# A change to a kernel

A Trainium2 kernel in raw Bass. Each change is traced through the code before it is run; then its result is given, and at the end why.

## The inputs

From the reference program:

~~~python
D_MODEL = 1024
BATCH = 1
SEQ = 512
DEPTH = 2
GRID_W = 64
CTX_LEN = 256
N_MIXERS = 2
NORM_EPS = 1e-6
MLA_HEADS = 8
QK_NOPE = 128
QK_ROPE = 64
V_DIM = 128
Q_LORA = 256
KV_LORA = 128
MLA_WIDTH = MLA_HEADS * V_DIM
MLA_IN_WIDTH = Q_LORA + KV_LORA + QK_ROPE + MLA_WIDTH
ROPE_AXIS_DIM = QK_ROPE // 2
ROPE_THETA = 10000.0
Q_BLOCK = 128
FOURIER_WIDTH = D_MODEL
FOURIER_GROUPS = 8
FOURIER_GROUP_DIM = FOURIER_WIDTH // FOURIER_GROUPS
N_MLA_LAYERS = (DEPTH + 1) // 2
N_FOURIER_LAYERS = DEPTH // 2
ADA_STD = 0.5 * D_MODEL ** -0.5
DEPTH_2 = 1
MOBA_HEADS = 8
MOBA_HEAD_DIM = 64
MOBA_BLOCK = 256
MOBA_TOPK = 3
MOBA_Q_CHUNK = 32
GLA_HEADS = 4
GLA_DK = D_MODEL // 2 // GLA_HEADS
GLA_DV = D_MODEL // GLA_HEADS
GLA_GATE_RANK = 16
GLA_GATE_TAU = 16.0
GLA_CHUNK = 64
T5_BUCKETS = 32
T5_MAX_DIST = 128
D_FF = 4 * D_MODEL
EPS = 1e-6
MOBA_WIDTH = MOBA_HEADS * MOBA_HEAD_DIM
GLA_K_WIDTH = GLA_HEADS * GLA_DK
GLA_V_WIDTH = GLA_HEADS * GLA_DV
D_IN = sum(IN_SPLIT_SIZES)
def setup_inputs(seed=0):
    out = dict(first_inputs(seed))
    for name, value in second_inputs(seed + 1).items():
        if name != "x":
            out[name + "_2"] = value
    return out
def setup_inputs(seed=0):
    import zlib
    import numpy as np
    out = dict(_drawn_inputs(seed))
    spreads = {}
    factors = {'ctx': 7.263,
     'norm_g': 8.0,
     'b_ada': 3.451,
     'mla_g_qa': 8.0,
     'mla_g_kva': 8.0,
     'moba_q_norm_g_2': 8.0,
     'moba_k_norm_g_2': 8.0,
     'gla_gate_bias_2': 4.037,
     'gla_out_norm_g_2': 3.493,
     't5_bias_2': 3.232}
    for name, (base, spread) in spreads.items():
        noise = np.random.default_rng([zlib.crc32(name.encode()), seed]).standard_normal(out[name].shape)
        drawn = base * np.exp(spread * noise) if base else spread * noise
        out[name] = jnp.asarray(drawn.astype(out[name].dtype))
    for name, factor in factors.items():
        out[name] = (out[name] * factor).astype(out[name].dtype)
    return out
~~~

## The kernel

This version passes the check below. Parts that the changes do not touch are left out, as marked.

~~~python
import math
from contextlib import ExitStack
import numpy as np
import concourse.bass as bass
from concourse import mybir
P = 128
T = 512
TC = 256
TK = T + TC
D = 1024
KC = D // P
TT = T // P
EPS = 1e-6
NEG = -1e30
# ... lines 15 to 20 left out
GRID_W = 64
GROUP = 128
HALF = T // 2
MH = 8
MD = 64
BUCKETS = 32
MAX_DIST = 128
TOEP = T + P
# ... lines 29 to 35 left out
A0, G1, HD, MO, FG, FZ, FO, MV, MK, MS, BM, GK, GG, BG, WO, FF = (
# ... lines 37 to 43 left out
def shape_constants():
# ... lines 45 to 53 left out
    row = np.repeat(np.arange(T // GRID_W), GRID_W).astype(np.float32)
    col = np.tile(np.arange(GRID_W), T // GRID_W).astype(np.float32)
    cos, sin = [], []
    for pos in (row, col):
# ... lines 58 to 72 left out
    d = T - 1 - np.arange(TOEP)
    exact = BUCKETS // 2
    large = exact + (np.log(np.maximum(d, 1).astype(np.float32) / np.float32(exact))
                     / np.float32(math.log(MAX_DIST / exact)) * np.float32(BUCKETS - exact)).astype(np.int32)
    bucket = np.where(d < exact, np.maximum(d, 0), np.minimum(large, BUCKETS - 1))
    out["bucket_hot"] = ((np.arange(BUCKETS)[:, None] == bucket[None, :]) & (d >= 0)).astype(np.float32)
    out["mask_row"] = np.tile(np.where(d >= 0, 0.0, NEG).astype(np.float32), (P, 1))
# ... lines 80 to 82 left out
        self.sem, self.base, self.k = sem, 0, 0
# ... lines 84 to 92 left out
def build(nc, d):
# ... lines 94 to 98 left out
    with ctx:
        KB = 1024
        BASE = 16512
        def at(name, kb, shape, dt=f32):
            return nc.alloc_sbuf_tensor_at(name, shape, dt, offset=BASE + int(kb * KB))
        def sem(name):
            return ctx.enter_context(nc.semaphore(name))
# ... lines 106 to 115 left out
        IDENT = at("ident", 152, [P, P])
        WT, KS = at("token_sums", 152.5, [P, 8, 2]), at("mk_head_sums", 152.5625, [P, TT, MH])
        WM, RT, EW = at("token_mix", 152.6875, [P, TT]), at("token_rstd", 152.71875, [P, TT]), at("token_eps", 152.75, [P, TT])
        QR = at("mq_rstd", 152.8125, [P, 4, TT, 2])
        ONES = at("ones", 153, [P, P])
# ... lines 121 to 125 left out
        CACT = at("c_act", 154.5625, [P, KC, 2])
# ... lines 127 to 134 left out
        RS = at("rstd", 156, [P, T])
        ACC = at("sq_sum", 158, [P, T])
        SQ = at("squares", 160, [P, 2, T])
        E = at("stage", 164, [P, 2, T])
# ... lines 139 to 162 stand in the diff
        RQ = at("cq_rstd", 146, [P, T])
        RKV = at("ckv_rstd", 140, [P, TK])
        CQH, CQL = at("cq_hi", 168, [P, 2, T], f32r), at("cq_lo", 172, [P, 2, T], f32r)
        CKH, CKL = at("ckv_hi", 176, [P, TK], f32r), at("ckv_lo", 179, [P, TK], f32r)
# ... lines 167 to 185 left out
        def m_slot(q):
            return slice(P * (q * (q + 1) // 2), P * ((q + 1) * (q + 2) // 2))
        BIAS = at("toeplitz_bias", 120, [P, MH, T])
# ... lines 189 to 227 left out
        PB = ctx.enter_context(nc.psum_tensor("psum", [P, 8 * T], f32))
        def bank(b, n=T, o=0):
            return PB[:, b * T + o:b * T + o + n]
# ... lines 231 to 242 left out
        def f(ap):
            return ap.bitcast(f32)
        raw_full = [sem(f"raw_full{s}") for s in range(2)]
        hi_done = sem("w_hi_done")
        lo_done = sem("w_lo_done")
        tile_done = sem("tile_done")
# ... lines 249 to 254 left out
        s_t5 = sem("t5_loaded")
        s_adaw = [sem("ada_loaded0"), sem("ada_loaded1")]
        ones_set = sem("ones_set")
        cols_t = sem("cols_transposed")
        cols_done = sem("cols_done")
        cact_done = sem("c_act_done")
# ... lines 261 to 271 stand in the diff
        bias_row = sem("bias_row_done")
        bias_out = sem("bias_stored")
        link_s = sem("vector_steps")
# ... lines 275 to 286 left out
        HALVES = (slice(0, HALF), slice(HALF, T))
# ... lines 288 to 324 left out
        toep = nc.dram_tensor("bias_scratch", (MH, P, TOEP), f32)
# ... lines 326 to 330 left out
        def tile_no(t0, i, j, per=4):
            return t0 + j if i is None else per * i + (t0 + j)
        def u_stage(c):
# ... lines 334 to 342 stand in the diff
            return AACC[(0, 1, 2, 0, 0, 2, 0, 1)[r]][:]
        def ada_source(r):
            return AD[0] if r == 0 else AL4 if r == 4 else AB[(r + 1) % 2]
# ... lines 346 to 352 left out
        def unit_out(j, u):
            if u == TURNED:
                return PB[:, 2 * T:2 * T + TK]
# ... lines 356 to 364 left out
        K_GAIN = slice(ROW["k_norm"], ROW["k_norm"] + 1)
# ... lines 366 to 374 left out
        def _(sp):
            def ada_weights(q):
                return d["w_ada"][q // 6, :, (q % 6) * T:(q % 6 + 1) * T].rearrange("(k p) n -> p k n", p=P)
            sp.dma_start(IDENT[:], d["identity"]).then_inc(s_const, 16)
            for n in range(2):
# ... lines 380 to 391 stand in the diff
                sp.dma_start(RAW[:, j % 2, :].rearrange("p (k n) -> p k n", k=k), src.rearrange("(k p) n -> p k n", p=P))\
                    .then_inc(raw_full[j % 2], 16)
            def key_rope_tile():
                sp.wait_ge(lo_done, 2)
                cols = RAW[:, 1, :].rearrange("p (k n) -> p k n", k=KC)
                src = d["mla_w_in"][:, 3 * P:3 * P + ROPE].rearrange("(k p) n -> p k n", p=P)
                sp.dma_start(cols[:, :, 0:ROPE], src).then_inc(kv_raw[1], 16)
                sp.dma_start(cols[:, :, ROPE:P], src).then_inc(raw_full[1], 16)
            def load(t0, n, w, c0):
                if n == 1:
                    for j in range(4):
                        load_tile(t0, None, j, w[:, c0 + j * P:c0 + (j + 1) * P], KC)
                else:
                    with sp.Fori(0, n) as i:
                        for j in range(4):
                            load_tile(t0, i, j, w[:, bass.ds(4 * P * i + (c0 + j * P), P)], KC)
# ... lines 408 to 423 stand in the diff
            sp.wait_ge(x_t, KC)
# ... lines 425 to 431 stand in the diff
            gate_tile(3)
            sp.wait_ge(tile_done, 4)
            gate_load(2)
# ... lines 435 to 439 left out
            def head_weights(h):
                sp.wait_ge(lo_done, HD + h - 1)
# ... lines 442 to 451 left out
            def out_tile(j):
                load_tile(MO + j - j % 4, None, j % 4, d["mla_w_out"][:, j * P:(j + 1) * P], KC)
# ... lines 454 to 473 left out
            mw, kw, vw = MH * MD, GH * DK, GH * DV
            sp.wait_ge(f_lo, KC)
            sp.wait_ge(bias_out, 16)
            sp.dma_start(BIAS[:], bass.AP(toep, P - 1, [[TOEP - 1, P], [P * TOEP, MH], [1, T]])).then_inc(s_bias, 16)
            for t0, c0 in ((MV, 2 * mw), (MK, mw)):
                for j in range(4):
                    load_tile(t0, None, j, w[2 * P * j:2 * P * (j + 1), c0:c0 + T], 2)
            gates = 3 * mw + 2 * kw + vw + RANK + vw
            for n in range(12):
                c0 = P * n if n < 4 else gates + P * (n - 4)
                load_tile(MS + n - n % 4, None, n % 4, w[:, c0:c0 + P], KC)
            for j in range(4):
                load_tile(BM, None, j, d["w_branch_moba_2"][:, 2 * P * j:2 * P * (j + 1)], 4)
            sp.wait_ge(o_lo, HEADS + MH)
# ... lines 488 to 492 left out
            with sp.Fori(0, 2) as i:
                for j in range(4):
                    load_tile(GK, i, j, w[:, bass.ds(2 * P * i + (3 * mw + kw * (j // 2) + P * (j % 2)), P)], KC, 12)
                for j in range(4):
                    load_tile(GK + 4, i, j, w[:, bass.ds(2 * DV * i + (3 * mw + 2 * kw + P * j), P)], KC, 12)
                for j in range(4):
                    load_tile(GK + 8, i, j, w[:, bass.ds(2 * DV * i + (low + RANK + P * j), P)], KC, 12)
# ... lines 500 to 502 left out
            def quarter(i):
                for b in range(8):
                    c = slice(D * 3 + P * b, D * 3 + P * (b + 1)) if i is None else bass.ds(D * i + P * b, P)
                    load_tile(FF + 48 * (i is None) + (b // 4) * 4, i, b % 4, d["w_up_2"][:, c], KC, 16)
                for b in range(8):
                    r = slice(D * 3, D * 4) if i is None else bass.ds(D * i, D)
                    load_tile(FF + 48 * (i is None) + 8 + (b // 4) * 4, i, b % 4, d["w_down_2"][r, P * b:P * (b + 1)], KC, 16)
# ... lines 510 to 513 left out
            for m in range(2 * TT):
                sp.wait_ge(out_c, m + 1)
                half = slice((m // TT) * T, (m // TT + 1) * T)
                sp.dma_start(d["out"][(m % TT) * P:(m % TT + 1) * P, half], OUT[:, m % TT, half]).then_inc(out_s, 16)
            sp.wait_ge(out_s, 16 * 2 * TT)
        @block.gpsimd
        def _(pool):
            def split_lo(t0, i, j, per=4):
                pool.wait_ge(hi_done, tile_no(t0 + 1, i, j, per))
                pool.tensor_tensor(WL[:, j, :], RAW[:, j % 2, :], f(WH[:, j, :]), ALU.subtract).then_inc(lo_done, 1)
# ... lines 524 to 527 left out
            def add_square(n, c, slot):
                pool.wait_ge(norm["sq"], so_far(n, "sq") + c + 1)
                pool.wait_ge(norm["acc"], so_far(n, "acc") + c + 2)
                pool.tensor_tensor(ACC[:], ACC[:], SQ[:, slot, :], ALU.add).then_inc(norm["acc"], 1)
# ... lines 532 to 538 left out
            def head_lo(h):
                pool.wait_ge(hi_done, HD + h + 1)
                pool.tensor_tensor(WL[:, h % 4, 0:768], RAW[:, h % 2, 0:768], f(WH[:, h % 4, 0:768]), ALU.subtract).then_inc(lo_done, 1)
# ... lines 542 to 546 left out
            def add_half_square(n, cols):
                pool.wait_ge(norm["sq"], n + 1)
                pool.wait_ge(norm["acc"], n + 2)
                pool.tensor_tensor(ACC[:, cols], ACC[:, cols], SQ[:, n % 2, cols], ALU.add).then_inc(norm["acc"], 1)
# ... lines 551 to 567 left out
            pool.wait_ge(ada_mm, ADA0 + 8)
            clear_sum(1)
            pool.memset(ACC2[:], 0.0).then_inc(s2_acc, 1)
            with pool.Fori(0, 2) as i:
                for j in range(4):
# ... lines 573 to 575 left out
                    pool.tensor_tensor(ACC2[:], ACC2[:], E[:, j % 2, :], ALU.add).then_inc(s2_acc, 1)
# ... lines 577 to 613 left out
        def _(act):
            def split_hi(t0, i, j, per=4):
                act.wait_ge(raw_full[j % 2], raw_count(t0, i, j, per))
                act.activation(WH[:, j, :], RAW[:, j % 2, :], ACT.Copy).then_inc(hi_done, 1)
# ... lines 618 to 626 left out
            def x_copy(c):
                act.wait_ge(x_t, c + 1)
                act.activation(HT[:, c, :], bank(c % 6), ACT.Copy).then_inc(x_copied, 1)
            for c in range(4):
                x_copy(c)
# ... lines 632 to 639 stand in the diff
            act.wait_ge(s_x[1], 16)
            for m in range(TT):
                if m >= 1:
                    act.wait_ge(row_ss, m)
                act.activation(JUNK[:], XTOK[:, m, :], ACT.Square, accum_out=RSC[:, m:m + 1]).then_inc(row_ss, 1)
# ... lines 645 to 668 stand in the diff
                act.activation(JUNK[:], CTOK[:, m, :], ACT.Square, accum_out=RSC[:, TT + m:TT + m + 1]).then_inc(row_ss, 1)
            act.wait_ge(row_ss, 7)
# ... lines 671 to 677 stand in the diff
            act.wait_ge(kv_raw[1], 16)
            split_hi(A0, None, 3)
            for c in range(KC):
                act.wait_ge(u0_e, KC + c + 1)
                act.activation(UCH[:, c, :], E[:, c % 2, 0:TC], ACT.Copy).then_inc(u0_hi, 1)
            for j in range(4):
# ... lines 684 to 687 left out
                elif j == 2:
# ... lines 689 to 695 left out
                split_hi(G1, None, j)
# ... lines 697 to 706 left out
            for r in range(7):
                act.wait_ge(tile_done, G1 + r + 1)
                act.activation(SG[:, r, :], bank(r % 4), ACT.Silu)
                if r < 4:
                    split_hi(G1 + 4, None, r)
# ... lines 712 to 717 left out
                elif r == 3:
                    act.wait_ge(a_n, 2)
                    act.activation(CQH[:], CQ[:], ACT.Copy).then_inc(a_hi, 1)
                elif r == 4:
                    act.wait_ge(a_n, 3)
                    act.activation(CKH[:], CK[:], ACT.Copy).then_inc(a_hi, 1)
            def unit(j, u):
                par, out = j % 2, unit_out(j, u)
                if u == ROPED:
                    act.wait_ge(un_e, j // 2 + 1)
                    rows = slice(ROPE * par, ROPE * (par + 1))
# ... lines 729 to 733 left out
                elif u == NOPED:
                    act.activation(QNH[:, par, :], out, ACT.Copy).then_inc(un_hi, 1)
                elif u == K_LAT:
                    act.activation(KNH[par][:, TC:TK], out, ACT.Copy).then_inc(un_hi, 1)
                elif u == K_CTX:
# ... lines 739 to 741 left out
            def exps(j, q):
                n = 4 * j + q
                act.wait_ge(s_max, n + 1)
                act.activation(PA[:, q % 2, :], PB[:, (4 + 2 * (q % 2)) * T:(4 + 2 * (q % 2)) * T + TK], ACT.Exp,
                               bias=NMAX[:, q % 2:q % 2 + 1], accum_out=PSUM_[:, q % 2:q % 2 + 1]).then_inc(s_exp, 1)
            def turned(j, q):
                n = 4 * j + q
                act.wait_ge(t_mm, n + 1)
                act.activation(PTH[:, :, q * P:(q + 1) * P], PB[:, 2 * T:2 * T + TK].rearrange("p (k n) -> p k n", n=P),
# ... lines 751 to 841 left out
            with act.Fori(0, 2) as i:
# ... lines 843 to 850 left out
                def a_in(j):
                    act.wait_ge(d_mm, 4 * i + (j + 1))
                    act.activation(AH[:, j % 2, :], PB[:, 4 * T:6 * T], ACT.Copy).then_inc(d_hi, 1)
# ... lines 854 to 997 left out
            with act.Fori(0, 2) as i:
# ... lines 999 to 1050 left out
                def out_gate(j):
                    act.wait_ge(tile_done, tile_no(GK + 9, i, j, 12))
                    act.activation(SG[:, 4 * i + j, :], bank(gate_out_bank(j)), ACT.Silu).then_inc(y_s, 1)
                    split_hi(GK + 12, i, j, 12)
# ... lines 1055 to 1081 left out
            with act.Fori(0, 2) as i:
                for j in range(4):
                    act.wait_ge(tile_done, tile_no(GG + 1, i, j))
                    act.activation(GSIG[:, 4 * i + j, :], bank(4 + j), ACT.Sigmoid).then_inc(gg_s, 1)
                    split_hi(GG + 4, i, j)
            with act.Fori(0, 2) as i:
                for j in range(4):
                    c = 4 * i + j
                    act.wait_ge(tile_done, tile_no(BG + 1, i, j))
                    split_hi(BG + 4, i, j)
                    act.wait_ge(x_e, c + 1)
                    act.activation(UH[:, c, :], E[:, j % 2, :], ACT.Copy).then_inc(x_hi, 1)
            with act.Fori(0, 2) as i:
                for j in range(4):
# ... lines 1096 to 1101 left out
                    split_hi(WO + 4, i, j)
            root(2, 4)
            def quarter(i):
                t0 = FF + 48 * (i is None)
                at8 = lambda k: 24 + k if i is None else 8 * i + k
                for b in range(8):
# ... lines 1108 to 1112 left out
                    split_hi(t0 + (b // 4) * 4 + 4, i, j, 16)
# ... lines 1114 to 1116 left out
                for b in range(8 if i is not None else 4):
                    j = b % 4
                    act.wait_ge(tile_done, tile_no(t0 + 8 + (b // 4) * 4 + 1, i, j, 16))
                    split_hi(t0 + (b // 4) * 4 + 12, i, j, 16)
# ... lines 1121 to 1127 left out
        def _(v):
            steps = Steps(link_s)
            def link(ins):
                ins.then_inc(link_s, 1)
                steps.k += 1
                v.wait_ge(link_s, steps.now())
            v.memset(ONES[:], 1.0).then_inc(ones_set, 1)
            v.memset(EPST[:], EPS).then_inc(ones_set, 1)
            v.memset(RSC[:], 0.0).then_inc(ones_set, 1)
# ... lines 1137 to 1159 stand in the diff
                two = lambda ap: ap.rearrange("p (g c) -> p g c", c=KC)[:, :, chunks]
                part = bank(7, 32).rearrange("p (g c n) -> p g c n", g=2, n=2)[:, :, chunks, :]
                bias = two(COLS[:, b0:b0 + 16])
                v.tensor_tensor(two(ADAL[0][:, 0:16]), part[:, :, :, 0], bias, ALU.add)
                link(v.tensor_tensor(two(ADAC[:]), part[:, :, :, 1], bias, ALU.add))
                scales, weights = slice(KC + 4 * half, KC + 4 * half + 4), COLS[:, g0 + 4 * half:g0 + 4 * half + 4]
                v.scalar_tensor_tensor(MULL[0][:, chunks], ADAL[0][:, scales], 1.0, weights, ALU.add, ALU.mult)
                v.scalar_tensor_tensor(MULC[:, chunks], ADAC[:, scales], 1.0, weights, ALU.add, ALU.mult).then_inc(mod_done, 1)
                v.wait_ge(mod_done, half + 1)
# ... lines 1169 to 1182 stand in the diff
                first_modulation(half)
                lat_e(4 * half)
                lat_e(4 * half + 1)
                for c in range(4 * half, 4 * half + 4):
                    if c < 4 * half + 2:
# ... lines 1188 to 1191 left out
            def ctx_e(c):
                v.wait_ge(xn_t, c + 1)
                if c >= 2:
                    v.wait_ge(u0_lo, KC + c - 1)
                v.tensor_scalar(E[:, c % 2, 0:TC], turned_ctx(c), MULC[:, c:c + 1], ADAC[:, c:c + 1], ALU.mult, ALU.add).then_inc(u0_e, 1)
            def ctx_lo(c):
                v.wait_ge(u0_hi, KC + c + 1)
                v.tensor_tensor(UCL[:, c, :], E[:, c % 2, 0:TC], f(UCH[:, c, :]), ALU.subtract).then_inc(u0_lo, 1)
# ... lines 1200 to 1206 left out
            def rotate(out, src, tmp):
                v.tensor_tensor(out, src, COS[:], ALU.mult)
                link(v.stream_shuffle(tmp, src, swap))
                link(v.tensor_tensor(tmp, tmp, SIN[:], ALU.mult))
                return v.tensor_tensor(out, out, tmp, ALU.add)
            link(v.tensor_scalar(QGAIN[:], COLS[:, ROW["q_norm"]:ROW["q_norm"] + 1], MD ** -0.5, None, ALU.mult))
            link(v.tensor_scalar(COLS[:, ROW["g_qa"]:ROW["g_qa"] + 2], COLS[:, ROW["g_qa"]:ROW["g_qa"] + 2], MLA_SCALE, None, ALU.mult))
            def modulation(r, k0=0, k1=KC):
                if k0 == 0:
                    v.wait_ge(s_adaw[r % 2], 16 * (1 + r // 2 + 1))
                    if r == 3:
                        v.wait_ge(ada_mm, ADA0 + 1)
# ... lines 1219 to 1222 left out
                for k in range(k0, k1):
                    into = acc if k == KC - 1 else part
                    if k:
                        ins = v.scalar_tensor_tensor(into, w[:, k, :], CACT[:, k, 0:1], part, ALU.mult, ALU.add)
                    else:
                        ins = v.tensor_scalar(into, w[:, k, :], CACT[:, k, 0:1], None, ALU.mult)
                    if k < KC - 1:
                        link(ins)
# ... lines 1231 to 1240 left out
            link(v.reciprocal(RQ[:], RQ[:]))
# ... lines 1242 to 1245 left out
            link(v.reciprocal(RKV[:], RKV[:]))
# ... lines 1247 to 1251 left out
            def unit(j, u):
# ... lines 1253 to 1256 left out
                elif u == NOPED:
                    v.tensor_tensor(QNL[:, par, :], out, f(QNH[:, par, :]), ALU.subtract).then_inc(un_lo, 1)
                elif u == ROPED:
                    hi, lo = slice(ROPE * par, ROPE * (par + 1)), slice(ROPE * (1 - par), ROPE * (2 - par))
                    v.tensor_tensor(QPS[lo, par, :], QPF[hi, :], f(QPS[hi, par, :]), ALU.subtract).then_inc(un_lo, 1)
                elif u == K_LAT:
                    v.tensor_tensor(KNL[par][:, TC:TK], out, f(KNH[par][:, TC:TK]), ALU.subtract).then_inc(un_lo, 1)
                elif u == K_CTX:
# ... lines 1265 to 1277 left out
            def top(j, q):
                n, par = 4 * j + q, q % 2
                v.wait_ge(s_mm, n + 1)
                v.reduce_max(NMAX[:, par:par + 1], PB[:, (4 + 2 * par) * T:(4 + 2 * par) * T + TK], AX, negate=True).then_inc(s_max, 1)
# ... lines 1282 to 1296 left out
            v.wait_ge(ada_mm, ADA0 + 4)
# ... lines 1298 to 1349 left out
            def attention_added(c, out, cols):
                v.scalar_tensor_tensor(HT[:, c, cols], out, ADAL[0][:, 16 + c:17 + c], HT[:, c, cols], ALU.mult, ALU.add).then_inc(norm["h"], 1)
# ... lines 1352 to 1360 left out
            def half_lo(h, c):
                n = KC * h + c
                v.wait_ge(norm["hi"], n + 1)
                v.scalar_tensor_tensor(UL[:, c, HALVES[h]], norm_stage(h, c), ADAL[1][:, c:c + 1], f(UH[:, c, HALVES[h]]),
                                       ALU.add, ALU.subtract).then_inc(norm["lo"], 1)
# ... lines 1366 to 1373 left out
            for c in range(4, KC):
                v.wait_ge(mo_half, c - 3)
                attention_added(c, bank(c - 4, HALF), HALVES[0])
                if c == 6:
                    v.wait_ge(ada_mm, ADA0 + 6)
# ... lines 1379 to 1404 left out
            v.wait_ge(ada_mm, ADA0 + 8)
            link(v.tensor_tensor(ADAL[1][:, 16:24], mod[:, 24:32, 0], COLS[:, b0 + 40:b0 + 48], ALU.add))
            with v.Fori(0, 2) as i:
# ... lines 1408 to 1415 left out
                def a_in(j):
                    v.wait_ge(d_hi, 4 * i + (j + 1))
                    v.tensor_tensor(AL[:, j % 2, :], PB[:, 4 * T:6 * T], f(AH[:, j % 2, :]), ALU.subtract).then_inc(d_lo, 1)
# ... lines 1419 to 1454 left out
            v.tensor_scalar(EW[:], WM[:], EPS / D, EPS ** 3, ALU.mult, ALU.add).then_inc(s2_mix, 1)
# ... lines 1456 to 1460 left out
            v.scalar_tensor_tensor(RS[:], RS[:], EPS, bank(2), ALU.mult, ALU.add).then_inc(s2_mix, 1)
            rstd(1)
            for c in range(KC + 1):
                if c < KC:
                    if c >= 2:
                        v.wait_ge(u0_lo, 2 * KC + c - 1)
                    v.scalar_tensor_tensor(E[:, c % 2, :], HT[:, c, :], MULC[:, c:c + 1], RS[:], ALU.mult, ALU.mult).then_inc(u0_e, 1)
                if c >= 1:
                    m = c - 1
                    v.wait_ge(u0_hi, 2 * KC + c)
                    v.tensor_tensor(UL[:, m, :], E[:, m % 2, :], f(UH[:, m, :]), ALU.subtract).then_inc(u0_lo, 1)
# ... lines 1472 to 1483 left out
            def key_normed(m):
# ... lines 1485 to 1487 left out
                v.tensor_tensor(KT[:, m, :].rearrange(heads, d=MD), bank(m).rearrange(heads, d=MD),
                                KS[:, m, :].unsqueeze(2).to_broadcast([P, MH, MD]), ALU.mult).then_inc(k_n, 1)
# ... lines 1490 to 1578 left out
            for h in range(GH):
                v.wait_ge(l_up, h + 1)
                v.tensor_scalar(MN[:, h, :], bank(h), COLS[:, gb + h:gb + h + 1], 0.0, ALU.add, ALU.min).then_inc(l_min, 1)
# ... lines 1582 to 1584 left out
            for h in range(GH):
                v.tensor_tensor_scan(BT[:, h, :], RST[:], MN[:, h, :], 0.0, ALU.mult, ALU.add).then_inc(b_done, 1)
            v.wait_ge(s_mask, 128)
            with v.Fori(0, 2) as i:
                steps.loop(i, 2 * 7)
                def operands(hh):
# ... lines 1591 to 1595 left out
                    v.tensor_tensor(QS[:, :, 2, :], QS[:, :, 1, :], ends[:, :, 0:1].to_broadcast([P, TT, CH]), ALU.mult).then_inc(g_e, 1)
# ... lines 1597 to 1608 left out
                    v.tensor_tensor(KST[hh][:, :, 1, :], KST[hh][:, :, 0, :], ends[:, :, 1:2].to_broadcast([P, TT, CH]), ALU.mult).then_inc(kd_e, 1)
# ... lines 1610 to 1630 left out
                def states(hh):
# ... lines 1632 to 1635 left out
                    for c in range(1, TT - 1):
                        link(ins)
                        ins = v.scalar_tensor_tensor(SALL[:, c, :], SALL[:, c - 1, :], BDEC[:, hh, c:c + 1], kv_bank(hh, c), ALU.mult, ALU.add)
# ... lines 1639 to 1673 left out
            with v.Fori(0, 2) as i:
                steps.loop(i, 4)
                for j in range(4):
# ... lines 1677 to 1679 left out
                    link(v.tensor_tensor(E[:, j % 2, :], bank(j), GSIG[:, c, :], ALU.mult))
                    v.tensor_tensor(E[:, j % 2, :], E[:, j % 2, :], MX[:, c, :], ALU.add).then_inc(x_e, 1)
# ... lines 1682 to 1684 left out
            with v.Fori(0, 2) as i:
                for j in range(4):
                    c = 4 * i + j
                    v.wait_ge(tile_done, tile_no(WO + 1, i, j))
                    v.tensor_tensor(HT[:, c, :], bank(j), HT[:, c, :], ALU.add).then_inc(norm["h"], 1)
# ... lines 1690 to 1693 left out
            link(v.tensor_tensor(RS[:], RS[:], RS[:], ALU.mult))
            def quarter(i):
                t0 = FF + 48 * (i is None)
                at8 = lambda k: 24 + k if i is None else 8 * i + k
                for b in range(8):
                    v.wait_ge(f_r, at8(b + 1))
                    link(v.tensor_tensor(SQ[:, b % 2, :], E[:, b % 2, :], E[:, b % 2, :], ALU.mult))
                    v.wait_ge(f_sq, at8(b + 1))
                    v.tensor_tensor(UL[:, b, :], SQ[:, b % 2, :], f(UH[:, b, :]), ALU.subtract).then_inc(f_ylo, 1)
                for b in range(8):
                    v.wait_ge(tile_done, tile_no(t0 + 8 + (b // 4) * 4 + 1, i, b % 4, 16))
                    link(v.tensor_tensor(FTMP[:, b % 2, :], bank(b % 4), RS[:], ALU.mult))
                    v.tensor_tensor(HT[:, b, :], FTMP[:, b % 2, :], HT[:, b, :], ALU.add).then_inc(f_h, 1)
# ... lines 1707 to 1714 left out
        def _(pe):
# ... lines 1716 to 1721 left out
            def product(t, j, xh, xl, n=KC, ready=None, before=0, out=None):
                pe.wait_ge(lo_done, t + 1)
# ... lines 1724 to 1733 left out
            for _ in range(18):
                pe.matmul(bank(6, P), ONES[:], ONES[:], start=True, stop=True)
            pe.wait_ge(s_const, 16)
            def turn_x(c, m0, m1):
                if c >= 6:
                    pe.wait_ge(x_copied, c - 5)
                for m in range(m0, m1):
                    mm = pe.transpose(bank(c % 6, P, m * P), XTOK[:, m, c * P:(c + 1) * P], IDENT[:])
# ... lines 1742 to 1750 left out
            pe.transpose(bank(7, NROWS), VROWS[:], IDENT[0:NROWS, 0:NROWS]).then_inc(cols_t, 1)
# ... lines 1752 to 1755 left out
            def ada(q, k0=0, k1=KC):
                if k0 == 0:
                    pe.wait_ge(s_adaq[q], 16)
# ... lines 1759 to 1802 stand in the diff
                if c >= 2:
                    pe.wait_ge(u0_e, KC + c - 1)
                for m in range(TC // P):
                    mm = pe.transpose(turned_ctx(c)[:, m * P:(m + 1) * P], CTOK[:, m, c * P:(c + 1) * P], IDENT[:])
# ... lines 1807 to 1829 stand in the diff
                    mm = three(bank(2 + j, TC), wsl(WH, j, k), wsl(WL, j, k), UCH[:, k, :], UCL[:, k, :], k == 0, k == KC - 1)
                mm.then_inc(tile_done, 1)
                if j == 2:
                    for n in range(2):
                        pe.wait_ge(a_sq, n + 1)
                        pe.matmul(bank(6), ONES[:], SQ[:, n, :], start=n == 0, stop=n == 1).then_inc(a_ss, 1)
            pe.wait_ge(a_sq, 3)
            pe.matmul(bank(4, TC, TC), ONES[:], SQ[:, 1, 0:TC], start=True, stop=True).then_inc(a_ss, 1)
            def lat_key_sums():
                pe.wait_ge(a_sq, 4)
                pe.wait_ge(a_sqrt, 1)
                pe.matmul(bank(6), ONES[:], SQ[:, 0, :], start=True, stop=True).then_inc(a_ss, 1)
            def modulation(r):
                pe.wait_ge(ada_used, r + 1)
                for b in range(4):
                    mm = pe.matmul(bank(5, 2, 2 * (4 * r + b)), ada_sum(r)[:, b * P:(b + 1) * P], ONES[:, 0:2], start=True, stop=True)
                mm.then_inc(ada_mm, 1)
# ... lines 1847 to 1856 left out
            def unit(j, u):
                if u == TURNED:
                    pe.wait_ge(lo_done, HD + 4)
                    for k in range(TK // P):
                        mm = pe.transpose(unit_out(j, u)[:, k * P:(k + 1) * P], CK[:, k * P:(k + 1) * P], IDENT[:])
                    mm.then_inc(un_mm, 1)
                    return
                pe.wait_ge(lo_done, HD + j + 1)
                if u == NOPED and j and j % 2 == 0:
                    pe.wait_ge(un_raw, j // 2)
                elif u == K_CTX and j:
                    pe.wait_ge(un_lo, unit_no(j, NOPED))
                elif u == K_LAT and j >= 2:
# ... lines 1870 to 1876 left out
                elif u == K_LAT:
# ... lines 1878 to 1881 left out
            def scores(j, q):
# ... lines 1883 to 1887 left out
                s = slice(q * P, (q + 1) * P)
                for b, (k0, k1) in enumerate(((0, T), (T, TK))):
                    out = bank(4 + 2 * par + b, k1 - k0)
                    three(out, QNH[:, j % 2, s], QNL[:, j % 2, s], KNH[j % 2][:, k0:k1], KNL[j % 2][:, k0:k1], True, False)
                    pe.matmul(out, QPS[:, j % 2, s], KPH[:, k0:k1], start=False, stop=False)
                    mm = pe.matmul(out, QPS[:, j % 2, s], KPL[:, k0:k1], start=False, stop=True)
                mm.then_inc(s_mm, 1)
            def turn(j, q):
# ... lines 1896 to 1898 left out
                for k in range(TK // P):
                    mm = pe.transpose(bank(2, P, k * P), PA[:, q % 2, k * P:(k + 1) * P], IDENT[:])
                mm.then_inc(t_mm, 1)
            def weigh(j, q0=0, q1=4):
# ... lines 1903 to 1905 left out
                s = slice(q0 * P, q1 * P)
# ... lines 1907 to 1917 left out
            pe.wait_ge(lo_done, G1 + 8)
# ... lines 1919 to 1952 left out
            for j in range(4):
                pe.wait_ge(lo_done, MO + j + 1)
# ... lines 1955 to 1961 left out
            def half_sums(h):
                pe.wait_ge(norm["acc"], 2 + 4 + 4 * (h + 1))
                pe.matmul(bank(3, HALF), ONES[:], ACC[:, HALVES[h]], start=True, stop=True).then_inc(norm["ss"], 1)
# ... lines 1965 to 1971 left out
            for j in range(4):
                pe.wait_ge(lo_done, MO + 4 + j + 1)
# ... lines 1974 to 1983 left out
            def sums(n, b):
                pe.wait_ge(norm["acc"], so_far(n, "acc") + KC + 2)
                pe.matmul(bank(b), ONES[:], ACC[:], start=True, stop=True).then_inc(norm["ss"], 1)
            for j in range(4):
                pe.wait_ge(lo_done, FG + j + 1)
# ... lines 1989 to 2038 left out
            def rows_tile(t, j, b, ready=None):
                pe.wait_ge(lo_done, t + j + 1)
# ... lines 2041 to 2058 left out
            pe.matmul(bank(2), ONES[:], ACC2[:], start=True, stop=True).then_inc(s2_ss, 1)
# ... lines 2060 to 2064 left out
            def tile(n, b, k0=0, k1=KC):
                if k0 == 0:
                    pe.wait_ge(lo_done, MS + n + 1)
# ... lines 2068 to 2078 left out
            pe.wait_ge(u0_lo, 3 * KC)
# ... lines 2080 to 2151 left out
            def branch(j):
                pe.wait_ge(lo_done, BM + j + 1)
# ... lines 2154 to 2158 left out
            pe.wait_ge(o_lo, HEADS + MH)
# ... lines 2160 to 2174 left out
            with pe.Fori(0, 2) as i:
# ... lines 2176 to 2222 left out
                def out_gate(j, k0=0, k1=KC):
                    if k0 == 0:
                        pe.wait_ge(lo_done, tile_no(GK + 9, i, j, 12))
# ... lines 2226 to 2237 left out
                for hh in range(2):
                    pe.wait_ge(lo_done, tile_no(GK + 6 + 2 * hh, i, 0, 12))
# ... lines 2240 to 2277 left out
            def result(half):
                pe.wait_ge(f_h, 3 * KC + 4 * (half + 1))
# ... lines 2280 to 2331 left out
~~~

## The check

Each version is built for the chip and then run in the instruction-level simulator with its race detector on. The run must end, and the outputs must be finite and agree with the reference within bounds. A version can fail by a data race, a semaphore race, a deadlock, NaN or inf, wrong values, a read of memory that it has not written, or a refusal by the build. The simulator fills memory that was never written with NaN and refuses most reads of bytes that still belong to an earlier tile.

## Change 1, to the kernel above

~~~diff
--- before.py
+++ after.py
@@ -139,24 +139,19 @@
         UCH = at("uc_hi", 88, [P, KC, TC], f32r)
         UCL = at("uc_lo", 96, [P, KC, TC], f32r)
         DIAG = at("rstd_diag", 160, [P, TT, P])
-        AROW = [at(f"ada_row{n}", 164 - 2 * n, [2, T]) for n in range(2)]
-        AROW += [at("ada_row2", 166, [4, T]), at("ada_row3", 204, [2, T])]
         XTOK = at("x_tok", 104, [P, TT, D])
         AD = [at("ada_w0", 120, [P, KC, T]), at("ada_w1", 136, [P, KC, T])]
         AB = [at("ada_back0", 104, [P, KC, T]), at("ada_back1", 88, [P, KC, T])]
         AL4 = at("ada_late", 168, [P, KC, T])
         AQ = [AD[0], AD[1], at("ada_w2", 32, [P, KC, T]), AB[1]]
         AACC = [at("ada_sum0", 156, [P, T]), at("ada_sum1", 158, [P, T]), at("ada_sum2", 204, [P, T])]
-        QHI, QLOW = at("ada_second_hi", 120, [P, KC, T], f32r), at("ada_second_lo", 136, [P, KC, T], f32r)
-        CSPLIT, SEL4 = at("c_act_split", 155.875, [P, KC, 4], f32r), at("row_pairs", 154.625, [4, 2])
         VROWS = at("vec_rows", 168, [NROWS, P])
         JUNK = at("junk", 170, [P, D])
         CTOK = at("ctx_tok", 174, [P, TC // P, D])
-        HOT = at("bucket_hot_sb", 184, [BUCKETS, TOEP])
-        MROW = at("mask_row_sb", 187, [P, TOEP])
+        HOT = at("bucket_hot_sb", 184, [BUCKETS + 1, TOEP])
         BROW = at("bias_row", 190, [P, TOEP])
         T5 = at("t5", 193, [BUCKETS, MH])
-        T5R = at("t5_spread", 193.125, [BUCKETS, P])
+        T5R = at("t5_spread", 193.125, [BUCKETS + 1, P])
         CQ = at("cq", 136, [P, 2, T])
         CK = at("ckv", 148, [P, TK])
         KP = at("kp", 143, [P, TK])
@@ -261,11 +256,10 @@
         ada_mm = sem("ada_multiplied")
         s_adaq, ada_used = [s_adaw[0], s_adaw[1], sem("ada_loaded2"), sem("ada_loaded3")], sem("ada_used")
         x_t = sem("x_transposed")
-        x_copied = sem("x_copied_then_quarter_hi")
+        x_copied = sem("x_copied")
         row_ss = sem("row_sums")
         x_scaled = sem("ctx_scaled")
-        diag_done, rs_mm, mod_done = sem("rstd_diag_then_quarter_lo"), sem("rstd_spread"), sem("mod0_done")
-        ada_row = sem("ada_rows_copied")
+        diag_done, rs_mm, mod_done = sem("rstd_diag"), sem("rstd_spread"), sem("mod0_done")
         xn_t = sem("xn_transposed")
         u0_e, u0_hi, u0_lo = sem("u0_e"), sem("u0_hi"), sem("u0_lo")
         bias_mm = sem("bias_mm")
@@ -334,9 +328,7 @@
             return bank(4 + c % 3)
         def turned_ctx(c):
             return bank(6 + c % 2, TC)
-        ADA0 = 6
-        def ada_row_bank(q):
-            return bank(6 if q < 2 else 2)
+        ADA0 = 4
         def ada_columns(q):
             return bank(7, 8, 8 * q)
         def ada_sum(r):
@@ -380,12 +372,6 @@
                 sp.dma_start(XTOK[:, 2 * n:2 * n + 2, :], d["x"][2 * P * n:2 * P * (n + 1), :].rearrange("(m p) n -> p m n", p=P)).then_inc(s_x[n], 16)
             for n, loaded in enumerate((s_adaq[0], s_first)):
                 sp.dma_start(AQ[0][:, 4 * n:4 * n + 4, :], ada_weights(0)[:, 4 * n:4 * n + 4, :]).then_inc(loaded, 16)
-            sp.dma_start(AQ[2][:], ada_weights(2)).then_inc(s_adaq[2], 16)
-            sp.dma_start(T5[:], d["t5_bias_2"]).then_inc(s_t5, 16)
-            sp.dma_start(HOT[:], d["bucket_hot"]).then_inc(s_t5, 16)
-            sp.dma_start(MROW[:], d["mask_row"]).then_inc(s_t5, 16)
-            for q in (1, 3):
-                sp.dma_start(AQ[q][:], ada_weights(q)).then_inc(s_adaq[q], 16)
             def load_tile(t0, i, j, src, k, per=4):
                 if t0 or j >= 2:
                     sp.wait_ge(lo_done, tile_no(t0 - 1, i, j, per))
@@ -408,16 +394,22 @@
             def gate_tile(r):
                 c0 = QL + KVL + ROPE + r * P
                 load_tile(G1 + r - r % 4, None, r % 4, d["mla_w_in"][:, c0:c0 + P], KC)
+            sp.dma_start(T5[:], d["t5_bias_2"]).then_inc(s_t5, 16)
+            sp.dma_start(HOT[0:BUCKETS, :], d["bucket_hot"]).then_inc(s_t5, 16)
+            sp.dma_start(HOT[BUCKETS:BUCKETS + 1, :], d["mask_row"][0:1, :]).then_inc(s_t5, 16)
             load_tile(A0, None, 0, d["mla_w_in"][:, 0:P], KC)
+            sp.dma_start(AQ[2][:], ada_weights(2)).then_inc(s_adaq[2], 16)
             load_tile(A0, None, 1, d["mla_w_in"][:, P:2 * P], KC)
+            sp.dma_start(AQ[1][:], ada_weights(1)).then_inc(s_adaq[1], 16)
+            load_tile(A0, None, 2, d["mla_w_in"][:, 2 * P:3 * P], KC)
+            sp.dma_start(AQ[3][:], ada_weights(3)).then_inc(s_adaq[3], 16)
             sp.dma_start(CTOK[:], d["ctx"].rearrange("(m p) n -> p m n", p=P)).then_inc(s_ctx, 16)
             sp.dma_start(COS[:], d["rope_cos"]).then_inc(s_mask, 16)
             sp.dma_start(SIN[:], d["rope_sin"]).then_inc(s_mask, 16)
             sp.dma_start(HPICK[:], d["head_pick"]).then_inc(s_mask, 16)
             def gate_load(r):
                 sp.dma_start(ada_source(r)[:], ada_weights(4 + r)).then_inc(s_adaw[r % 2], 16)
-            load_tile(A0, None, 2, d["mla_w_in"][:, 2 * P:3 * P], KC)
-            sp.wait_ge(ada_mm, 4)
+            sp.wait_ge(ada_mm, 1)
             gate_load(0)
             key_rope_tile()
             sp.wait_ge(row_ss, TT + 1)
@@ -425,7 +417,7 @@
             gate_load(1)
             gate_tile(0)
             gate_tile(1)
-            sp.wait_ge(bias_row, 2)
+            sp.wait_ge(bias_row, 3)
             sp.dma_start(toep.ap().rearrange("h (a b) t -> (h a) b t", b=MH), BROW[:].unsqueeze(1).to_broadcast([P, MH, TOEP]))\
                 .then_inc(bias_out, 16)
             gate_tile(2)
@@ -632,8 +624,6 @@
             act.wait_ge(cols_done, 1)
             for n in range(2):
                 act.activation(CACT[:, :, n], COLS[:, 8 * n:8 * n + 8], ACT.Silu).then_inc(cact_done, 1)
-            act.wait_ge(cact_done, 2)
-            act.activation(CSPLIT[:, :, 0:2], CACT[:], ACT.Copy).then_inc(cact_done, 1)
             for c in range(4, KC):
                 x_copy(c)
             act.wait_ge(s_x[0], 16)
@@ -645,24 +635,14 @@
             act.wait_ge(row_ss, TT)
             act.wait_ge(ones_set, 3)
             act.activation(RSC[:, 0:TT], RSC[:, 0:TT], ACT.Sqrt, scale=1.0 / D, bias=EPST[:]).then_inc(row_ss, 1)
-            def ada_row_copy(n, q, done):
-                act.wait_ge(ada_mm, done)
-                act.activation(AROW[n][:], ada_row_bank(q)[0:4 if q == 1 else 2, :], ACT.Copy).then_inc(ada_row, 1)
-            ada_row_copy(0, 0, 1)
-            ada_row_copy(1, 2, 2)
-            act.wait_ge(s_adaq[1], 16)
-            for n in range(4):
-                act.activation(QHI[:, 2 * n:2 * n + 2, :], AQ[1][:, 2 * n:2 * n + 2, :], ACT.Copy).then_inc(x_copied, 1)
             def lat_hi(c):
                 act.wait_ge(u0_e, c + 1)
                 act.activation(UH[:, c, :], u_stage(c), ACT.Identity, bias=ADAL[0][:, c:c + 1]).then_inc(u0_hi, 1)
-            ada_row_copy(2, 1, 4)
-            split_hi(A0, None, 0)
+            for j in range(2):
+                split_hi(A0, None, j)
             for c in range(4):
                 lat_hi(c)
-                if c == 0:
-                    split_hi(A0, None, 1)
-            ada_row_copy(3, 3, 5)
+            split_hi(A0, None, 2)
             act.wait_ge(s_ctx, 16)
             for m in range(TC // P):
                 act.wait_ge(row_ss, TT + 1 + m)
@@ -671,7 +651,6 @@
             act.activation(RSC[:, TT:6], RSC[:, TT:6], ACT.Sqrt, scale=1.0 / D, bias=EPST[:]).then_inc(row_ss, 1)
             for c in range(4, KC):
                 lat_hi(c)
-            split_hi(A0, None, 2)
             act.wait_ge(row_ss, 9)
             for m in range(TC // P):
                 act.activation(CTOK[:, m, :], CTOK[:, m, :], ACT.Copy, scale=RSC[:, TT + m:TT + m + 1]).then_inc(x_scaled, 1)
@@ -1137,23 +1116,17 @@
             v.wait_ge(cols_t, 1)
             v.tensor_copy(COLS[:, 0:NROWS], bank(7, NROWS)).then_inc(cols_done, 1)
             v.wait_ge(cols_done, 1)
+            v.wait_ge(s_t5, 48)
+            v.memset(T5R[BUCKETS:BUCKETS + 1, :], 1.0).then_inc(bias_row, 1)
+            v.tensor_copy(T5R[0:BUCKETS, :].rearrange("b (h a) -> b h a", h=MH), T5[:].unsqueeze(2).to_broadcast([BUCKETS, MH, P // MH]))\
+                .then_inc(bias_row, 1)
+            v.wait_ge(bias_mm, 1)
+            v.tensor_copy(BROW[:], PB[:, 0:TOEP]).then_inc(bias_row, 1)
             v.wait_ge(row_ss, TT + 1)
             link(v.reciprocal(RSC[:, 0:TT], RSC[:, 0:TT]))
             v.wait_ge(s_const, 16)
             for m in range(TT):
                 v.tensor_scalar(DIAG[:, m, :], IDENT[:], RSC[:, m:m + 1], None, ALU.mult).then_inc(diag_done, 1)
-            link(v.tensor_tensor(SEL4[:], IDENT[0:4, 0:2], IDENT[0:4, 2:4], ALU.add))
-            v.wait_ge(cact_done, 3)
-            v.tensor_tensor(CSPLIT[:, :, 2:4], CACT[:], f(CSPLIT[:, :, 0:2]), ALU.subtract).then_inc(cact_done, 1)
-            v.wait_ge(s_t5, 48)
-            v.tensor_copy(T5R[:].rearrange("b (h a) -> b h a", h=MH), T5[:].unsqueeze(2).to_broadcast([BUCKETS, MH, P // MH]))\
-                .then_inc(bias_row, 1)
-            for n in range(4):
-                v.wait_ge(x_copied, KC + n + 1)
-                k = slice(2 * n, 2 * n + 2)
-                v.tensor_tensor(QLOW[:, k, :], AQ[1][:, k, :], f(QHI[:, k, :]), ALU.subtract).then_inc(diag_done, 1)
-            v.wait_ge(bias_mm, 1)
-            v.tensor_tensor(BROW[:], PB[:, 0:TOEP], MROW[:], ALU.add).then_inc(bias_row, 1)
             b0, g0 = ROW["b_ada"], ROW["norm_g"]
             def first_modulation(half):
                 chunks = slice(4 * half, 4 * half + 4)
@@ -1169,14 +1142,12 @@
             def lat_e(c):
                 if c >= 3:
                     v.wait_ge(u0_lo, c - 2)
-                elif c == 2:
-                    v.wait_ge(ada_row, 3)
                 v.scalar_tensor_tensor(u_stage(c), HT[:, c, :], MULL[0][:, c:c + 1], bank(3), ALU.mult, ALU.mult).then_inc(u0_e, 1)
             def lat_lo(c):
                 v.wait_ge(u0_hi, c + 1)
                 v.scalar_tensor_tensor(UL[:, c, :], u_stage(c), ADAL[0][:, c:c + 1], f(UH[:, c, :]), ALU.add, ALU.subtract).then_inc(u0_lo, 1)
             for half in range(2):
-                v.wait_ge(ada_mm, ADA0 if half else 3)
+                v.wait_ge(ada_mm, ADA0 if half else 2)
                 if half == 0:
                     v.wait_ge(rs_mm, 1)
                     v.wait_ge(x_copied, KC)
@@ -1759,44 +1730,25 @@
                 for k in range(k0, k1):
                     if q == 0 and k == 4:
                         pe.wait_ge(s_first, 16)
-                    mm = pe.matmul(ada_row_bank(q)[0:2, :], CACT[:, k, :], AQ[q][:, k, :], start=k == 0, stop=k == KC - 1)
+                    for b in range(4):
+                        mm = pe.matmul(ada_columns(q)[:, 2 * b:2 * b + 2], AQ[q][:, k, b * P:(b + 1) * P], CACT[:, k, :],
+                                       start=k == 0 and b == 0, stop=k == KC - 1 and b == 3)
                 if k1 == KC:
                     mm.then_inc(ada_mm, 1)
-            def turn_row(n, q):
-                pe.wait_ge(ada_row, n + 1)
-                for b in range(4):
-                    out, row = ada_columns(q)[:, 2 * b:2 * b + 2], AROW[n][:, b * P:(b + 1) * P]
-                    if q == 1:
-                        mm = pe.matmul(out, row, SEL4[:], start=True, stop=True)
-                    else:
-                        mm = pe.transpose(out, row, IDENT[0:2, 0:2])
-                return mm
             pe.wait_ge(cact_done, 2)
-            pe.wait_ge(x_copied, KC)
             ada(0)
             pe.wait_ge(x_copied, KC)
-            ada(2)
+            pe.wait_ge(bias_row, 2)
+            pe.matmul(bank(0), T5R[:], HOT[:, 0:T], start=True, stop=True)
+            pe.matmul(bank(1, P), T5R[:], HOT[:, T:TOEP], start=True, stop=True).then_inc(bias_mm, 1)
+            for _ in range(16):
+                pe.matmul(bank(6, P), ONES[:], ONES[:], start=True, stop=True)
+            ada(2, 0, 4)
             pe.wait_ge(diag_done, TT)
             for m in range(TT):
                 mm = pe.matmul(bank(3, P, m * P), ONES[:], DIAG[:, m, :], start=True, stop=True)
             mm.then_inc(rs_mm, 1)
-            turn_row(0, 0)
-            pe.wait_ge(bias_row, 1)
-            pe.matmul(bank(0), T5R[:], HOT[:, 0:T], start=True, stop=True)
-            pe.matmul(bank(1, P), T5R[:], HOT[:, T:TOEP], start=True, stop=True).then_inc(bias_mm, 1)
-            turn_row(1, 2).then_inc(ada_mm, 1)
-            pe.wait_ge(cact_done, 4)
-            for k in range(KC):
-                pe.wait_ge(x_copied, KC + k // 2 + 1)
-                pe.matmul(ada_row_bank(1)[0:4, :], CSPLIT[:, k, :], QHI[:, k, :], start=k == 0, stop=False)
-            for k in range(KC):
-                pe.wait_ge(diag_done, TT + k // 2 + 1)
-                mm = pe.matmul(ada_row_bank(1)[0:2, :], CSPLIT[:, k, 0:2], QLOW[:, k, :], start=False, stop=k == KC - 1)
-            mm.then_inc(ada_mm, 1)
-            ada(3)
-            def last_columns():
-                turn_row(2, 1)
-                turn_row(3, 3).then_inc(ada_mm, 1)
+            ada(2, 4, KC)
             def turn_ctx(c):
                 if c == 0:
                     pe.wait_ge(x_scaled, 2)
@@ -1807,23 +1759,30 @@
                 mm.then_inc(xn_t, 1)
             def lat_step(j, k):
                 return three(bank(j), wsl(WH, j, k), wsl(WL, j, k), UH[:, k, :], UL[:, k, :], k == 0, k == KC - 1)
+            def lat_steps(k0, k1):
+                for k in range(k0, k1):
+                    pe.wait_ge(u0_lo, k + 1)
+                    for j in range(2):
+                        mm = lat_step(j, k)
+                        if k == KC - 1:
+                            mm.then_inc(tile_done, 1)
             pe.wait_ge(lo_done, 2)
-            pe.wait_ge(bias_row, 2)
+            pe.wait_ge(bias_row, 3)
+            lat_steps(0, 2)
+            pe.wait_ge(mod_done, 1)
+            ada(1)
+            lat_steps(2, 4)
+            ada(3)
+            pe.wait_ge(lo_done, 3)
+            for k in range(4):
+                lat_step(2, k)
+            lat_steps(4, KC)
+            for k in range(4, KC):
+                lat_step(2, k)
+            pe.wait_ge(lo_done, 4)
             for k in range(KC):
-                pe.wait_ge(u0_lo, k + 1)
-                for j in range(2):
-                    mm = lat_step(j, k)
-                    if k == KC - 1:
-                        mm.then_inc(tile_done, 1)
-                if k == 0:
-                    pe.wait_ge(mod_done, 1)
-                    last_columns()
-            for j in range(2, 4):
-                pe.wait_ge(lo_done, j + 1)
-                for k in range(KC):
-                    mm = lat_step(j, k)
-                    if j == 3:
-                        turn_ctx(k)
+                lat_step(3, k)
+                turn_ctx(k)
             for j in range(2, 4):
                 for k in range(KC):
                     pe.wait_ge(u0_lo, KC + k + 1)
~~~

### Trace

1. Hunks in order.
 - Allocations: AROW, QHI, QLOW, CSPLIT, SEL4 and MROW go. HOT and T5R grow to 33 partitions.
 - Semaphores: `ada_row` goes, and `x_copied` and `diag_done` lose their second role.
 - `ADA0` goes from 6 to 4, and `ada_row_bank` goes.
 - sp: T5, HOT and the mask row move first. AQ[2], AQ[1] and AQ[3] are interleaved with tiles 0 to 2. The wait before `gate_load(0)` becomes `ada_mm` 1, and the `bias_row` wait becomes 3.
 - act: the CSPLIT, row and QHI copies go, and the splits of A0 move.
 - vector: the T5R row memset and the bias block move before the reciprocal. The first half of modulation waits `ada_mm` 2.
 - PE: ada writes columns of bank 7 directly, the bias product has K = 33, sixteen filler products go to bank 6, and the latent steps are reordered around ada(1) and ada(3).

2. Space. HOT takes 640·4 = 2560 bytes, from 184 to 186.5 KB. CTOK ends at 182, and BROW starts at 190. T5R takes 512 bytes from 193.125, and T5 ends before that. Only partition counts grow, so nothing new overlaps along the free dimension.

3. Is row 32 of both bias operands written before PE reads it? HOT[32:33] comes from `d["mask_row"][0:1, :]`, and `v.wait_ge(s_t5, 48)` covers all three DMAs. `v.memset(T5R[BUCKETS:BUCKETS + 1, :], 1.0)` starts at partition 32. The two writes raise `bias_row` to 2, and PE waits 2 after that vector wait. The product adds 1.0·(-1e30) or 1.0·0, as the removed MROW add did, with K = 33 on both sides. `v.tensor_copy(BROW[:], PB[:, 0:TOEP])` makes 3, which matches sp and the PE wait before bank 0 is reused.

4. Does the early `v.wait_ge(bias_mm, 1)` close a cycle? PE needs `cact_done` 2, q0's data, `x_copied` 8 and `bias_row` 2. Act's copies need `x_t`, and CACT, with the copies behind it, needs `cols_done`, which precedes the wait. None needs DIAG, so there is no cycle.

5. Ada columns in bank 7. q0 uses columns 0-7, q2 16-23, q1 8-15 and q3 24-31. Only k = 0, b = 0 has start. By the Trainium skill's PSUM page that clears the bits of the whole bank but not the data, so b = 1..3 at k = 0 overwrite and later k accumulate. Does q2's split at k = 4 lose sums? Between its halves PE writes only bank 3, so no start touches bank 7. When q1 starts, q0 and q2 are finished. The view (g c n) puts g = 1, c = 0..3 at columns 16-23, which is q2, so the first half needs q0 and q2. That is `ada_mm` 2. The second half waits 4 = ADA0.

6. Bank 7 collisions. COLS was copied before `cact_done` 2. ada(1) follows `pe.wait_ge(mod_done, 1)`, so the vector read of the first half is over. `turn_ctx(1)` writes bank 7 columns 0-255. It comes after `lat_steps(4, KC)`, whose wait for `u0_lo` 8 follows `first_modulation(1)`. No overlap.

7. Other banks. The fillers write bank 6 before ada(2). `lat_e(2)` writes bank 6 after `ada_mm` 2, so the deleted `ada_row` wait has no remaining object. `lat_e(3)` reuses bank 4 behind `u0_lo` 1. `lat_step(3, k)` overwrites bank 3 only after `u0_lo` 8, past every read of the spread rstd. Bank 2 is free after `x_copied` 8.

8. Latent loop. `lat_steps(0, 2)` needs `u0_lo` 1 and 2. Vector makes lat_e(0), (1), (2), lat_lo(0), lat_e(3), lat_lo(1), and act supplies `u0_hi`. `lat_step(2, 0..3)` follows `lat_steps(2, 4)`, hence `u0_lo` 4, and `lo_done` 3. Act's `split_hi(A0, None, 2)` follows lat_hi(3), which needs nothing from the second half. The second half needs ada(3), ahead of the wait for `lo_done` 3. Tiles 0 and 1 each increment once at k = 7. Pool's A0 order is left out; no cycle shows in the printed lines.

9. Reuse of ada buffers. `gate_load(0)` overwrites AD[0] = AQ[0]. `sp.wait_ge(ada_mm, 1)` proves ada(0) complete, and its wait on s_adaw[0] ≥ 16 is already met. UCH and UCL lie over AQ[3], but `xn_t` follows ada(3) on PE. CQ lies over AQ[1], but `tile_done` 1 follows ada(1). Bytes are safe there.

10. What of s_adaw[1]? `s_adaq[1]` is the same semaphore. AQ[1]'s DMA adds 16, and `gate_load(1)` adds 16 more through `.then_inc(s_adaw[r % 2], 16)`. PE's ada(1) waits only for 16. Does anything hold `gate_load(1)` until q1 has landed? sp passes `ada_mm` 1 (q0 only), `lo_done` 1 for tile 2, `lo_done` 2 in `key_rope_tile`, `row_ss` 5, and `x_t` 8.

11. Those sources are tested. `lo_done` 2 needs `hi_done` 2, thus the two A0 tiles; act splits them directly after the sqrt. `row_ss` 5 and `x_t` 8 need x only. None waits on s_adaw[1] or on `ada_mm` 3. Before the change `sp.wait_ge(ada_mm, 4)` implied the QHI products, and so q1's arrival. That ordering is gone.

12. Does being on one sp queue help? The Trainium skill's DMA page says completion is not FIFO per issuing engine and that two DMAs in flight sharing one semaphore can fill each other's count. With q1 at 15 of 16, an early engine increment of `gate_load(1)` meets PE's wait for 16 while part of AQ[1] is missing. PE reaches that wait late, after `mod_done` 1, but lateness is not an order. The suspicion stands.

13. Could the destination make this a plain data race first? `gate_load(1)` writes 104-120, the XTOK bytes, ordered by `x_t` and `row_ss`. Its bytes are disjoint from AQ[1]. The defect is in which increments meet the wait.

14. Remaining counts. Later waits of the form ADA0 + n match four first increments. Vector's `16 * (1 + r // 2 + 1)` still gives 32 for r = 1, the full total after both DMAs.

15. Weighing: arithmetic, banks, capacity and cycles close. The one open fault is PE's wait for s_adaw[1] ≥ 16, which the increments of q1 and of `gate_load(1)` can both meet. The forecast is a semaphore race. The remaining doubt is whether the detector counts two DMAs of one queue as ordered.

Verdict before the run: it fails with a semaphore race (chance of passing: 36 in 100).

### Result

The version failed with a semaphore race.

~~~text
SemaphoreRace: PE (I-5750) waits for semaphore $114 ada_loaded1 >= 16, which can be met by SP (I-228) (incremented it to 16) and also by SP (I-243) (incremented it to 32): on hardware the wait may pass after either.
~~~

## Trying a fix

Steps 10 to 12 found it. `SP (I-228)` is the AQ[1] load that brings `ada_loaded1` to 16; `SP (I-243)` is `gate_load(1)`, bringing it to 32. `PE (I-5750)` is ada(1)'s wait. A repair must order the second load after the first has landed, without holding it for PE's later products.

~~~diff
--- before.py
+++ after.py
@@ -415,4 +415,5 @@
             sp.wait_ge(row_ss, TT + 1)
             sp.wait_ge(x_t, KC)
+            sp.wait_ge(s_adaq[1], 16)
             gate_load(1)
             gate_tile(0)
~~~

The new wait precedes the second DMA, so only AQ[1]'s load can meet it, and the later increments follow the 16 that PE counts. That load was issued earlier without needing this wait, so no cycle appears, and totals and space stay the same. `s_adaw[0]` is already ordered by `ada_mm` 1. A second fault in left-out pool or PE lines could still show, but the printed counts close, so a pass is likely. Chance of passing: 86 in 100.

The patched version passed the check.

The run confirms that sp's wait for `s_adaq[1]` 16 clears the reported race and that no second fault shows in the check; the patched version was not run on a chip. The patch cures the fault with little order added. It gives up one overlap: `gate_load(1)`, and the sp loads behind it, can no longer issue while AQ[1] is in flight. The try says that a repair must order the second load after the first has landed; that is too strict. Ordering `gate_load(1)` after PE has passed its wait would also do, and so would a separate semaphore for q1.

## Why change 1 failed

The rule that decides the case: an increment which a wait did not count is safe when it is ordered after that wait, or after the increments which the wait counted. The message shows neither order.

Before the change, `sp.wait_ge(ada_mm, 4)` supplied it: the fourth increment followed the q1 products, hence act's `act.wait_ge(s_adaq[1], 16)`.

By the Trainium skill's DMA page a chip could be harmed too: PE could multiply part of AQ[1] before it lands.

The trace in hindsight. The forecast of the trace was right. Step 10 found the shared semaphore, and steps 11 and 12 showed that nothing on sp orders the two DMAs.

Step 11 is false in "`row_ss` 5 and `x_t` 8 need x only": the sqrt behind `row_ss` 5 also waits `ones_set` 3 and stands behind `act.wait_ge(cols_done, 1)`, while PE's transposes stand behind `pe.wait_ge(s_const, 16)`. None of these depends on AQ[1], so the conclusion holds.

Step 8's order of `lat_e` and `lat_lo` rests partly on left-out lines.

The result settles step 15's doubt: the checker does not treat the two increments as ordered by the shared sp queue.

To carry over. When a change lowers or moves a wait that gated a DMA, list every DMA that increments the same semaphore under any alias, and check that the later DMA still issues only after the waiter of the earlier count has passed its wait, or after that count has fully arrived.
